# A change to a kernel

A Trainium2 kernel in Tile for eight cores. Each change is traced through the code before it is run; then its result is given, and at the end why.

## The inputs

From the reference program:

~~~python
D_MODEL = 1024
BATCH = 1
SEQ = 2048
DEPTH = 1
D_MIX = D_MODEL
D_CONV = D_MIX // 2
CONV_GROUPS = 8
CONV_GROUP_DIM = D_CONV // CONV_GROUPS
CONV_K_MIX = 3
DN_HEADS = 4
DN_HEAD_DIM = (D_MIX - D_CONV) // DN_HEADS
DN_QK = DN_HEADS * DN_HEAD_DIM
DN_V = DN_HEADS * DN_HEAD_DIM
CONV_K_QKV = 4
CHUNK = 64
FFN_HIDDEN = ((8 * D_MODEL // 3 + 255) // 256) * 256
N_MOD = 6
EPS = 1e-6
P_IN = 3 * D_CONV + 2 * DN_QK + 2 * DN_V + 2 * DN_HEADS
kernel_name = 'hybrid_conv_deltanet_adaln_layer'
_drawn_inputs = setup_float32
def setup_float32(seed: int = 0) -> dict:
    key = jax.random.key(0)
    ks = jax.random.split(key, 20)
    f32 = jnp.float32
    L, D = DEPTH, D_MODEL
    def normal(k, shape, scale):
        return jax.random.normal(k, shape, f32) * scale
    dt = jnp.exp(jax.random.uniform(ks[12], (L, DN_HEADS), f32) * (math.log(0.1) - math.log(0.001)) + math.log(0.001))
    return {
        'x': normal(ks[0], (BATCH, SEQ, D), 1.0),
        'c': normal(ks[1], (BATCH, D), 1.0),
        'w_ada': normal(ks[2], (L, D, N_MOD * D), 0.5 * D ** -0.5),
        'b_ada': normal(ks[3], (L, N_MOD * D), 0.02),
        'w_ada_final': normal(ks[4], (D, 2 * D), 0.5 * D ** -0.5),
        'b_ada_final': normal(ks[5], (2 * D,), 0.02),
        'g_norm_mix': 1.0 + normal(ks[6], (L, D), 0.1),
        'g_norm_ffn': 1.0 + normal(ks[7], (L, D), 0.1),
        'g_norm_final': 1.0 + normal(ks[8], (D,), 0.1),
        'w_in': normal(ks[9], (L, D, P_IN), D ** -0.5),
        'conv_w_mix': normal(ks[10], (L, CONV_K_MIX, D_CONV), CONV_K_MIX ** -0.5),
        'conv_w_qkv': normal(ks[11], (L, CONV_K_QKV, 2 * DN_QK + DN_V), CONV_K_QKV ** -0.5),
        'a_log': jnp.log(jax.random.uniform(ks[13], (L, DN_HEADS), f32, minval=1.0, maxval=16.0)),
        'dt_bias': dt + jnp.log(-jnp.expm1(-dt)),
        'g_conv_out': 1.0 + normal(ks[14], (L, D_CONV), 0.1),
        'g_dn_out': 1.0 + normal(ks[15], (L, DN_HEAD_DIM), 0.1),
        'w_out': normal(ks[16], (L, D_MIX, D), D_MIX ** -0.5),
        'w_gate_up': normal(ks[17], (L, D, 2 * FFN_HIDDEN), D ** -0.5),
        'w_down': normal(ks[18], (L, FFN_HIDDEN, D), FFN_HIDDEN ** -0.5),
    }
def setup_float32(seed=0):
    import zlib
    import numpy as np
    out = dict(_drawn_inputs(seed))
    spreads = {}
    factors = {'a_log': 11.51,
     'g_conv_out': 3.069,
     'g_dn_out': 4.508,
     'g_norm_ffn': 2.769,
     'dt_bias': 2.739}
    for name, (base, spread) in spreads.items():
        noise = np.random.default_rng([zlib.crc32(name.encode()), seed]).standard_normal(out[name].shape)
        drawn = base * np.exp(spread * noise) if base else spread * noise
        out[name] = jnp.asarray(drawn.astype(out[name].dtype))
    for name, factor in factors.items():
        out[name] = (out[name] * factor).astype(out[name].dtype)
    return out
def setup_inputs():
    return {k: jnp.asarray(v).astype(jnp.bfloat16) for k, v in setup_float32(0).items()}
~~~

## The kernel

This version passes the check below. Parts that the changes do not touch are left out, as marked.

~~~python
import concourse.bass as bass
import concourse.tile as tile
from concourse import mybir
from concourse.replica_groups import get_cc_xor_peer_info
BF = mybir.dt.bfloat16
F32 = mybir.dt.float32
ACT = mybir.ActivationFunctionType
ALU = mybir.AluOpType
GROUPS = [list(range(8))]
P = 128
D = 1024
TOK = 256
HB = 260
EPS = 1e-6
NHID = 22
LNEXP = "natural_log_exp_and_others"
SILU = "silu_and_others"
EXP = "exp_and_others"
def input_shard_spec():
    return {}
def kernel(tc, ins, outs):
    nc = tc.nc
    cst_cm = tc.tile_pool(name="cst", bufs=1)
    wp_cm = tc.tile_pool(name="wp", bufs=8)
    ps_cm = tc.psum_pool(name="ps", bufs=2)
    with cst_cm as cst, wp_cm as wp, ps_cm as ps, tc.manual_schedule():
        body(tc, nc, ins, outs, cst, wp, ps)
def body(tc, nc, ins, outs, cst, wp, ps):
# ... lines 29 to 31 left out
    sub, act_, vec, pool, pe = nc.sync, nc.scalar, nc.vector, nc.gpsimd, nc.tensor
    def bank(tag, nm="bk"):
        return ps.tile([P, 512], F32, tag=tag, bufs={"pp": 2, "pd": 4, "po": 2}[tag], name=nm)
    wide = [False, 0]
    def pproj():
        wide[1] += 1
        return bank("po" if wide[0] and wide[1] % 2 else "pp", "pp")
    def pd():
        return bank("pd", "pd")
    def po():
        return bank("po", "po")
    def pt(tag="pd"):
        return ps.tile([P, 1024], BF, tag=tag, bufs={"pp": 2, "pd": 4}[tag], name="pt")
    def mm(o, l, r, start, stop):
        return pe.matmul(o, lhsT=l, rhs=r, start=start, stop=stop)
    def after(inst, dep):
        tc.add_manual_dep(
            inst.ins,
            dep.ins.name,
            mybir.DependencyInfo(mybir.DependencyClass.Sync, mybir.DependencyReason.DATA),
            reason="keep the DMA queues short ahead of an exchange",
        )
    streams = []
    def fill(n=1):
        while n > 0 and streams:
            try:
                next(streams[0])
                n -= 1
            except StopIteration:
                streams.pop(0)
    def finish(gen):
        if gen in streams:
            streams.remove(gen)
            for _ in gen:
                pass
    def add(gen):
        streams.append(gen)
        return gen
    e1_cm = tc.tile_pool(name="e1", bufs=1)
    e1 = e1_cm.__enter__()
    c_rows = cst.tile([8, P], BF, name="c_rows")
# ... lines 73 to 75 left out
    xs = cst.tile([P, 2, D], BF, name="xs")
    xv = x[0, bass.ds(pid * 256, 256), :].rearrange("(t p) d -> p t d", p=P)
    wa = wp.tile([P, 8, 256], BF, tag="wc", name="wa")
    sub.dma_start(out=wa[:], in_=wada[:, bass.ds(pid * 256, 256)].rearrange("(k p) c -> p k c", p=P))
    sub.dma_start(out=xs[:, 0, :], in_=xv[:, 0, :])
    act_.preload_act_table_set(LNEXP)
    xh = e1.tile([4, D], BF, tag="lr", name="xh")
    sub.dma_start(out=xh[:], in_=x[0, bass.ds((pid * 256 + 2044) % 2048, 4), :])
    sub.dma_start(out=xs[:, 1, :], in_=xv[:, 1, :])
    bA = e1.tile([1, 256], BF, name="bA")
    sub.dma_start(out=bA[:], in_=ins["b_ada"][0:1, bass.ds(pid * 256, 256)])
    prm = e1.tile([56, P], BF, name="prm")
    prm2 = e1.tile([25, P], BF, name="prm2")
    sub.dma_start(out=prm[48:56, :], in_=ins["g_norm_mix"][0].rearrange("(f p) -> f p", p=P))
    sub.dma_start(out=prm[0:48, :], in_=ins["conv_w_qkv"][0].rearrange("j (f p) -> (j f) p", p=P))
    def wtile(nm, pool_=None):
        return (pool_ or wp).tile([P, 8, 512], BF, tag="wc", name=nm)
    def wload(t, src, lo=0, hi=512):
        return sub.dma_start(out=t[:, :, lo:hi], in_=src[:, lo:hi].rearrange("(k p) c -> p k c", p=P))
    wk = wtile("wk")
    wload(wk, w_in[0, :, 2048:2560], 0, 256)
    alog = e1.tile([P, 4], BF, name="alog")
    dtb = e1.tile([P, 4], BF, name="dtb")
    wab = e1.tile([P, 8, 8], BF, name="wab")
# ... lines 100 to 102 left out
    ones_b = e1.tile([P, P], BF, name="ones_b")
    pool.memset(ones_b[:], 1.0)
    ident = cst.tile([P, P], BF, name="ident")
    pool.affine_select(out=ident[:], in_=ones_b[:], pattern=[[-1, P]], compare_op=ALU.is_equal, fill=0.0, base=0, channel_multiplier=1)
    zer = e1.tile([P, 512], BF, name="zer")
    vec.memset(zer[:], 0.0)
    eps_t = cst.tile([P, 1], F32, name="eps_t")
    pool.memset(eps_t[:], EPS)
    eps2_t = cst.tile([P, 1], F32, name="eps2_t")
    pool.memset(eps2_t[:], EPS * EPS * P)
    nhalf = cst.tile([P, 8], F32, name="nhalf")
    pool.memset(nhalf[:], -0.5)
    grp = e1.tile([P, P], BF, name="grp")
    pool.memset(grp[:], 0.0)
    pool.memset(grp[0:64, 0:64], 1.0 / 64)
    pool.memset(grp[64:128, 64:128], 1.0 / 64)
    m_incl = e1.tile([P, P], BF, name="m_incl")
    pool.affine_select(out=m_incl[:], in_=ones_b[:], pattern=[[1, P]], compare_op=ALU.is_ge, fill=0.0, base=0, channel_multiplier=-1)
    m_gt = e1.tile([P, P], BF, name="m_gt")
    pool.affine_select(out=m_gt[:], in_=ones_b[:], pattern=[[-1, P]], compare_op=ALU.is_gt, fill=0.0, base=0, channel_multiplier=1)
    m_strict = e1.tile([P, P], BF, name="m_strict")
    pool.tensor_tensor(out=m_strict[:], in0=m_incl[:], in1=ident[:], op=ALU.subtract)
    flagtab = e1.tile([P, 8], F32, name="flagtab")
    pool.memset(flagtab[:], 1.0)
    pool.memset(flagtab[:, 0:1], 0.0)
    def keep_warm(n):
        wps = po()
        for _ in range(n):
            mm(wps[:], ident[:], zer[:], True, True)
    gA = e1.tile([P, 8, 2], F32, name="gA")
# ... lines 133 to 136 left out
    cse = e1.tile([P, 8], F32, name="cse")
    act_.activation(cse[:], tp[:, 0:8], ACT.Exp, scale=-1.0)
    vec.tensor_scalar(out=cse[:], in0=cse[:], scalar1=1.0, scalar2=None, op0=ALU.add)
    vec.reciprocal(out=cse[:], in_=cse[:])
    act_cols = e1.tile([P, 8], BF, name="act_cols")
    vec.tensor_tensor(out=act_cols[:], in0=cse[:], in1=tp[:, 0:8], op=ALU.mult)
    flag = e1.tile([P, 1], F32, name="flag")
    vec.tensor_copy(out=flag[:], in_=flagtab[:, bass.ds(pid, 1)])
# ... lines 145 to 150 left out
    colA = e1.tile([P, 2], F32, name="colA")
    xss = [e1.tile([P, 1], F32, name=f"xss{t}") for t in range(2)]
    xr = [e1.tile([P, 1], F32, name=f"xr{t}") for t in range(2)]
    junk = cst.tile([P, D], BF, name="junk")
    xn = e1.tile([P, 2, D], BF, tag="xnwu", name="xn")
    xT = e1.tile([P, 8, TOK], BF, tag="gb", name="xT")
    cols = e1.tile([P, 56], F32, name="cols")
    colsb = e1.tile([P, 56], BF, name="colsb")
    cols2 = cst.tile([P, 25], F32, name="cols2")
    def x_norm(t):
        act_.activation(junk[:], xs[:, t, :], ACT.Square, accum_out=xss[t][:])
        act_.activation(xr[t][:], xss[t][:], ACT.Ln, scale=1.0 / D, bias=eps_t[:])
        act_.activation(xr[t][:], xr[t][:], ACT.Exp, scale=-0.5)
    def x_scale(t):
        vec.tensor_scalar(out=xn[:, t, :], in0=xs[:, t, :], scalar1=xr[t][:], scalar2=None, op0=ALU.mult)
    def x_transpose(t):
        for half in range(2):
            tp = pt()
            for k in range(4):
                pe.transpose(tp[:, k * P : (k + 1) * P], xn[:, t, (half * 4 + k) * P : (half * 4 + k + 1) * P], ident[:])
            o_ = xT[:, half * 4 : half * 4 + 4, t * P : (t + 1) * P]
            tv = tp[:, 0:512].rearrange("p (k n) -> p k n", n=P)
            if half == 0:
                vec.tensor_copy(out=o_, in_=tv)
            else:
                act_.copy(out=o_, in_=tv)
    x_norm(0)
    hx = pt("pp")
    for k in range(8):
        pe.transpose(hx[:, k * 4 : (k + 1) * 4], xh[:, k * P : (k + 1) * P], ident[0:4, 0:4])
    xhs = e1.tile([P, 8, 4], BF, name="xhs")
    xhq = e1.tile([P, 8, 4], BF, name="xhq")
    rh = e1.tile([P, 4], F32, name="rh")
    vec.tensor_copy(out=colA[:], in_=pr[:, 0:2])
# ... lines 185 to 188 left out
    vec.tensor_copy(out=xhs[:], in_=hx[:, 0:32].rearrange("p (k n) -> p k n", n=4))
    vec.tensor_tensor(out=xhq[:], in0=xhs[:], in1=xhs[:], op=ALU.mult)
# ... lines 191 to 200 left out
    colsk = e1.tile([P, 48], BF, name="colsk")
    vec.tensor_copy(out=cols[:], in_=tpc[:, 0:56])
    vec.tensor_copy(out=colsb[:], in_=tpc[:, 0:56])
    vec.tensor_scalar(out=colsk[:], in0=tpc[:, 0:48], scalar1=0.5, scalar2=None, op0=ALU.mult)
# ... lines 205 to 207 left out
    xhn = e1.tile([P, 8, 4], F32, name="xhn")
    vec.tensor_tensor(out=xhn[:], in0=xhs[:], in1=rh[:].unsqueeze(1).to_broadcast([P, 8, 4]), op=ALU.mult)
    keep_warm(5)
    nA = e1.tile([P, 4], F32, name="nA")
    act_.activation(nA[:], alog[:], ACT.Exp)
    G1 = e1.tile([P, 8], F32, name="G1")
    S1 = gA[:, 0:4, :].rearrange("p r j -> p (r j)")
    vec.scalar_tensor_tensor(out=G1[:], in0=gA[:, 4:8, :].rearrange("p r j -> p (r j)"), scalar=1.0, in1=cols[:, 48:56], op0=ALU.add, op1=ALU.mult)
    hT = e1.tile([P, 8, HB], BF, name="hT")
# ... lines 217 to 221 left out
    hh = e1.tile([P, 8, 4], F32, name="hh")
    vec.scalar_tensor_tensor(out=hh[:], in0=xhn[:], scalar=flag[:], in1=G1[:].unsqueeze(2).to_broadcast([P, 8, 4]), op0=ALU.mult, op1=ALU.mult)
    vec.scalar_tensor_tensor(out=hT[:, :, 0:4], in0=S1.unsqueeze(2).to_broadcast([P, 8, 4]), scalar=flag[:], in1=hh[:], op0=ALU.mult, op1=ALU.add)
    diag = e1.tile([P, 12, 4, P], BF, tag="big", name="diag")
    dmix = e1.tile([P, 3, P], BF, name="dmix")
    qcols = colsb[:, 0:48].rearrange("p (j f) -> p f j", f=12)
    kcols = colsk[:].rearrange("p (j f) -> p f j", f=12)
    def mkdiag(f, eng):
        eng.tensor_tensor(out=diag[:, f], in0=ident[:].unsqueeze(1).to_broadcast([P, 4, P]), in1=(kcols if 4 <= f < 8 else qcols)[:, f, :].unsqueeze(2).to_broadcast([P, 4, P]), op=ALU.mult)
    ident4 = e1.tile([P, 4, P], BF, name="ident4")
    pool.tensor_copy(out=ident4[:], in_=ident[:].unsqueeze(1).to_broadcast([P, 4, P]))
    for f in (4, 5, 6, 7):
        mkdiag(f, pool)
    def fh(ap, i, half=0):
        b = 1 << i
        return ap.rearrange("p (n w) -> p n w", w=2 * b)[:, :, half * b : (half + 1) * b]
    def fh4(ap, i, half=0):
        b = 1 << i
        return ap.rearrange("p h (n w) -> p h n w", w=2 * b)[:, :, :, half * b : (half + 1) * b]
    blkt = e1.tile([P, P], BF, name="blkt")
    blk = [ident[:]]
    off = 0
    for i in range(6):
# ... lines 245 to 247 left out
        src = blk[-1].rearrange("p (n w) -> p n w", w=2)
        pool.tensor_tensor(out=dst, in0=src[:, :, 0], in1=src[:, :, 1], op=ALU.add)
        blk.append(dst)
    TU = [e1.tile([P, 2, 4, P], BF, name=f"TU{t}") for t in range(2)]
    U = [TU[t][:, 1] for t in range(2)]
    Xt = [[TU[t][:, 0]] + [e1.tile([P, 4, P], BF, tag=f"x{t}_{i}", name=f"X{t}_{i}")[:] for i in range(1, 7)] for t in range(2)]
    for t in range(2):
        for a in range(2):
            pool.tensor_copy(out=TU[t][:, a], in_=ident4[:])
    for i in range(1, 7):
        for t in range(2):
            pool.tensor_copy(out=Xt[t][i], in_=ident4[:])
    after(wload(wk, w_in[0, :, 2048:2560], 256, 512), sentA)
    sub.dma_start(out=prm2[0:12, :], in_=ins["conv_w_mix"][0].rearrange("j (f p) -> (j f) p", p=P))
# ... lines 262 to 268 left out
    wb1 = wp.tile([P, 8, 256], BF, tag="wc", name="wb1")
    sub.dma_start(out=wb1[:], in_=ins["w_ada_final"][:, bass.ds(pid * 256, 256)].rearrange("(k p) c -> p k c", p=P))
    bB = e1.tile([1, 768], BF, name="bB")
    sub.dma_start(out=bB[:, 0:512], in_=ins["b_ada"][0:1, bass.ds(pid * 512 + 2048, 512)])
    sub.dma_start(out=bB[:, 512:768], in_=ins["b_ada_final"][:].unsqueeze(0)[:, bass.ds(pid * 256, 256)])
    wq = wtile("wq")
    wload(wq, w_in[0, :, 1536:2048])
# ... lines 276 to 283 left out
    gfin = cst.tile([P, D], BF, name="gfin")
    sub.dma_start(out=gfin[:], in_=ins["g_norm_final"][:].partition_broadcast(P))
    wo = []
    for n in range(2):
        wo.append(wtile(f"wo{n}"))
        wload(wo[n], ins["w_out"][0, :, n * 512 : (n + 1) * 512])
    pab = pd()
    for t in range(2):
# ... lines 292 to 294 left out
    asb = e1.tile([P, 2, 4], F32, name="asb")
    vec.tensor_tensor(out=asb[:], in0=abv[:, :, 0:4], in1=dtb[:].unsqueeze(1).to_broadcast([P, 2, 4]), op=ALU.add)
    nab = e1.tile([P, 2, 4], F32, name="nab")
    vec.scalar_tensor_tensor(out=nab[:], in0=asb[:], scalar=-1.0, in1=asb[:], op0=ALU.mult, op1=ALU.min)
    beta = e1.tile([P, 2, 4], F32, name="beta")
    act_.activation(beta[:], abv[:, :, 4:8], ACT.Exp, scale=-1.0)
    act_.activation(nab[:], nab[:], ACT.Exp)
    up1 = e1.tile([P, 2, 4], F32, name="up1")
    um1 = e1.tile([P, 2, 4], F32, name="um1")
    lnu = e1.tile([P, 2, 4], F32, name="lnu")
    tiny = e1.tile([P, 2, 4], F32, name="tiny")
    vec.tensor_scalar(out=up1[:], in0=nab[:], scalar1=1.0, scalar2=None, op0=ALU.add)
    act_.activation(lnu[:], up1[:], ACT.Ln)
    act_.preload_act_table_set(EXP)
    vec.tensor_scalar(out=um1[:], in0=up1[:], scalar1=-1.0, scalar2=None, op0=ALU.add)
    vec.scalar_tensor_tensor(out=tiny[:], in0=um1[:], scalar=0.0, in1=nab[:], op0=ALU.is_equal, op1=ALU.mult)
    vec.tensor_scalar(out=um1[:], in0=um1[:], scalar1=1e-30, scalar2=None, op0=ALU.max)
    vec.reciprocal(out=um1[:], in_=um1[:])
    vec.tensor_tensor(out=um1[:], in0=um1[:], in1=nab[:], op=ALU.mult)
    vec.tensor_tensor(out=um1[:], in0=um1[:], in1=lnu[:], op=ALU.mult)
    vec.tensor_tensor(out=nab[:], in0=um1[:], in1=tiny[:], op=ALU.add)
    sp = e1.tile([P, 2, 4], F32, name="sp")
    vec.scalar_tensor_tensor(out=sp[:], in0=asb[:], scalar=0.0, in1=nab[:], op0=ALU.max, op1=ALU.add)
    g = e1.tile([P, 2, 4], F32, name="g")
    vec.scalar_tensor_tensor(out=g[:], in0=sp[:], scalar=-1.0, in1=nA[:].unsqueeze(1).to_broadcast([P, 2, 4]), op0=ALU.mult, op1=ALU.mult)
    gall = e1.tile([P, 2, 8], BF, name="gall")
    gf = g[:].rearrange("p t h -> p (t h)")
    vec.tensor_copy(out=gall[:, 0, :], in_=gf)
    vec.tensor_tensor(out=gall[:, 1, :], in0=gf, in1=gall[:, 0, :], op=ALU.subtract)
    def proj_units(wt, f, evac, lo=0, bk=pproj):
        pp = bk()
        for k in range(8):
            mm(pp[:, 0 : HB - lo], wt[:, k, f * P : (f + 1) * P], hT[:, k, lo:HB], k == 0, k == 7)
            if k == 3:
                yield
        evac(pp)
        yield
    def qkv_proj(wt, nm):
        raw = e1.tile([P, 4, HB], BF, tag="raw", bufs=2, name=nm + "_raw")
        def gen(f):
            def ev(pp):
                if nm != "k" or f < 3:
                    act_.copy(out=raw[:, f, :], in_=pp[:, 0:HB])
                else:
                    vec.tensor_copy(out=raw[:, f, :], in_=pp[:, 0:HB])
            return proj_units(wt, f, ev, bk=po if nm == "k" and f > 1 else pproj)
        return raw, gen
    def qkv_conv(raw, base, o, halved=False):
        for f2 in range(2):
            pc = pproj()
            for fi in range(2):
# ... lines 346 to 348 left out
                if fi == 0:
                    yield
            ov_, pv_ = o[:, f2 * 2 : f2 * 2 + 2, :], pc[:].rearrange("p (f n) -> p f n", n=TOK)
            if halved:
                th = e1.tile([P, 2, TOK], F32, tag=("lr", "xnwu")[f2], name="th")
                act_.activation(th[:], pv_, ACT.Tanh)
                vec.scalar_tensor_tensor(out=ov_, in0=th[:], scalar=1.0, in1=pv_, op0=ALU.add, op1=ALU.mult)
            else:
                act_.activation(ov_, pv_, ACT.Silu)
            yield
    def run(gen):
        for _ in gen:
            pass
    kraw, kgen = qkv_proj(wk, "k")
    kT = e1.tile([P, 4, TOK], BF, name="kT")
    vT = e1.tile([P, 4, TOK], BF, name="vT")
    qT = e1.tile([P, 4, TOK], BF, name="qT")
    run(kgen(0))
    run(kgen(1))
    ed_s = e1.tile([P, 2, 4, P], BF, name="ed_s")
    ed_i = e1.tile([P, 2, 4, P], BF, name="ed_i")
    egrow = e1.tile([P, 2, 4, P], BF, name="egrow")
    def mkrD(t):
        rD = e1.tile([P, 2, 4, P], BF, tag="rD", bufs=2, name=f"rD{t}")
        for hl in range(2):
            vec.tensor_tensor(out=rD[:, hl], in0=m_incl[:].unsqueeze(1).to_broadcast([P, 4, P]), in1=gall[:, hl, t * 4 : t * 4 + 4].unsqueeze(2).to_broadcast([P, 4, P]), op=ALU.mult)
        return rD
    def decay_mm(t, rD):
        pD = pd()
        pG = pd()
        for hl in range(2):
            mm(pD[:], m_gt[:], rD[:, hl].rearrange("p h c -> p (h c)"), hl == 0, hl == 1)
        for hl in range(2):
            mm(pG[:], ones_b[:], rD[:, hl].rearrange("p h c -> p (h c)"), hl == 0, hl == 1)
        act_.activation(ed_i[:, t].rearrange("p h c -> p (h c)"), pD[:], ACT.Exp)
        act_.activation(egrow[:, t].rearrange("p h c -> p (h c)"), pG[:], ACT.Exp)
        vec.tensor_tensor(out=ed_s[:, t], in0=ed_i[:, t], in1=m_strict[:].unsqueeze(1).to_broadcast([P, 4, P]), op=ALU.mult)
    rD0 = mkrD(0)
    run(kgen(2))
    rD1 = mkrD(1)
    run(kgen(3))
    pg = pd()
    for a, mat in enumerate((m_incl, m_gt, ones_b)):
        for hl in range(2):
            mm(pg[:, a * 8 : a * 8 + 8], mat[:], gall[:, hl, :], hl == 0, hl == 1)
    ex = e1.tile([P, 24], F32, name="ex")
    act_.activation(ex[:], pg[:, 0:24], ACT.Exp)
    decay_mm(0, rD0)
    ksq = e1.tile([P, 4, TOK], BF, tag="sq", name="ksq")
    def ksquare(f2):
        sl = kT[:, f2 * 2 : f2 * 2 + 2, :]
        vec.tensor_tensor(out=ksq[:, f2 * 2 : f2 * 2 + 2, :], in0=sl, in1=sl, op=ALU.mult)
    kc = qkv_conv(kraw, 4, kT, halved=True)
    next(kc)
    next(kc)
    ksquare(0)
    decay_mm(1, rD1)
    run(kc)
    ksquare(1)
    act_.preload_act_table_set(SILU)
    vec.tensor_scalar(out=beta[:], in0=beta[:], scalar1=1.0, scalar2=None, op0=ALU.add)
    vec.reciprocal(out=beta[:], in_=beta[:])
    vraw, vgen = qkv_proj(wv, "v")
    run(vgen(0))
    v1 = vgen(1)
    next(v1)
    def sumsq_mm(sq):
        pq = pd()
        for t in range(2):
            for h in range(4):
                i = t * 4 + h
                mm(pq[:, i : i + 1], sq[:, h, t * P : (t + 1) * P], ones_b[:, 0:1], True, True)
        return pq
    pkk = []
    for t in range(2):
# ... lines 424 to 427 left out
        pkk.append(p_)
    run(v1)
    pk = sumsq_mm(ksq)
    ktp = []
# ... lines 432 to 436 left out
    ssk = e1.tile([P, 8], F32, name="ssk")
    rk2 = e1.tile([P, 8], F32, name="rk2")
    mv = e1.tile([P, 2, 4], F32, name="mv")
    rk = e1.tile([P, 2, 4], F32, name="rk")
    nk = e1.tile([P, 2, 4], F32, name="nk")
    av = e1.tile([P, 2, 4], F32, name="av")
    kd = e1.tile([P, 2, 4], F32, name="kd")
    def f8(ap):
        return ap.rearrange("p t h -> p (t h)")
    exI = e1.tile([P, 2, 4, P], BF, name="exI")
    for t in range(2):
        pool.tensor_tensor(out=exI[:, t], in0=ident4[:], in1=ex[:, 16 + t * 4 : 20 + t * 4].unsqueeze(2).to_broadcast([P, 4, P]), op=ALU.mult)
    vec.tensor_scalar(out=ssk[:], in0=pk[:, 0:8], scalar1=EPS, scalar2=None, op0=ALU.add)
    vec.reciprocal(out=rk2[:], in_=ssk[:])
    vec.scalar_tensor_tensor(out=f8(mv[:]), in0=rk2[:], scalar=-1.0, in1=f8(beta[:]), op0=ALU.mult, op1=ALU.mult)
    pool.tensor_tensor(out=f8(rk[:]), in0=ssk[:], in1=nhalf[:], op=ALU.pow)
    for f in (8, 9, 10, 11):
        mkdiag(f, pool)
    M = e1.tile([P, 2, 4, P], BF, tag="M", name="M")
    for t in range(2):
        for h in range(4):
            vec.scalar_tensor_tensor(out=M[:, t, h, :], in0=pkk[t][:, h * P : (h + 1) * P], scalar=mv[:, t, h : h + 1], in1=ed_s[:, t, h, :], op0=ALU.mult, op1=ALU.mult)
    XR = e1.tile([P, 2, 4, 2 * P], BF, name="XR")
    kdec = e1.tile([P, 2, 4, P], BF, name="kdec")
    ktok = e1.tile([P, 2, 4, P], BF, name="ktok")
    for t in range(2):
        act_.copy(out=ktok[:, t].rearrange("p h c -> p (h c)"), in_=ktp[t][:, 0:512])
    run(vgen(2))
    run(vgen(3))
    exn = e1.tile([P, 8], F32, name="exn")
    vec.tensor_scalar(out=exn[:], in0=ex[:, 0:8], scalar1=-1.0, scalar2=None, op0=ALU.mult)
    def gen_v():
        yield from qkv_conv(vraw, 8, vT)
    gB = cst.tile([P, 8, 6], F32, name="gB")
    rows = {}
    colB = e1.tile([P, 6], F32, name="colB")
    def gen_vtok():
        tp = pt("pp")
        pe.transpose(tp[:, 0:25], prm2[:], ident[0:25, 0:25])
        vec.tensor_copy(out=cols2[:], in_=tp[:, 0:25])
        for j in range(3):
            pool.tensor_scalar(out=dmix[:, j, :], in0=ident[:], scalar1=cols2[:, j * 4 + 3 : j * 4 + 4], scalar2=None, op0=ALU.mult)
        for t in range(2):
            tp = pt("pp")
            for h in range(4):
                pe.transpose(tp[:, h * P : (h + 1) * P], vT[:, h, t * P : (t + 1) * P], ident[:])
            vec.tensor_tensor(out=XR[:, t, :, P : 2 * P], in0=tp[:, 0:512].rearrange("p (h c) -> p h c", c=P), in1=nk[:, t, :].unsqueeze(2).to_broadcast([P, 4, P]), op=ALU.mult)
            yield
    def gen_B():
        pB = pproj()
        for j in range(6):
            w_, c_ = (wb0, j) if j < 4 else (wb1, j - 4)
            for k in range(8):
                mm(pB[:, j : j + 1], w_[:, k, c_ * P : (c_ + 1) * P], act_cols[:, k : k + 1], k == 0, False)
            mm(pB[:, j : j + 1], bB[:, j * P : (j + 1) * P], ones_b[0:1, 0:1], False, True)
            if j % 2 == 1 and j < 5:
                yield
        vec.tensor_copy(out=colB[:], in_=pB[:, 0:6])
        with tc.collective(replica_groups=GROUPS, shared_outs=[gB[:]], sems=1) as cc:
            inc = cc.remote_dma_broadcast_einops(gB[:], colB[:], remote_sem=cc.sems[0], repeat="R p f -> S p R f")
            cc.wait_inc(cc.sems[0], inc, acquire=[gB[:]])
        yield
    G2 = cst.tile([P, 8], F32, name="G2")
    S2 = cst.tile([P, 8], F32, name="S2")
    def gen_B2():
        gbb = e1.tile([P, 48], BF, name="gbb")
        vec.tensor_copy(out=gbb[:], in_=gB[:].rearrange("p r j -> p (r j)"))
        tB = pt("pp")
        pe.transpose(tB[0:48, 0:P], gbb[:], ident[:])
        gbr = e1.tile([48, P], BF, name="gbr")
        vec.tensor_copy(out=gbr[:], in_=tB[0:48, 0:P])
        vec.scalar_tensor_tensor(out=G2[:].rearrange("p (r j) -> p r j", j=4), in0=gB[:, 4:6, 0:4], scalar=1.0, in1=cols2[:, 12:20].rearrange("p (r j) -> p r j", j=4), op0=ALU.add, op1=ALU.mult)
        vec.tensor_copy(out=S2[:].rearrange("p (r j) -> p r j", j=4), in_=gB[:, 2:4, 0:4])
        gd = nc.dram_tensor("mod_rows", [8, 768], BF)
        sub.dma_start(out=gd[:, :].rearrange("r (b p) -> (r b) p", p=P), in_=gbr[:])
        for nm in ("gm", "gf", "so", "go"):
            rows[nm] = cst.tile([P, D], BF, name="row_" + nm)
        for nm, blocks in (
            ("gm", [(0, 0, 0, 512), (512, 1, 0, 512)]),
            ("gf", [(0, 6, 0, 512), (512, 7, 0, 512)]),
            ("so", [(r * 256, r, 512, 256) for r in range(4)]),
            ("go", [((r - 4) * 256, r, 512, 256) for r in range(4, 8)]),
        ):
            for dst, r, src, n in blocks:
                sub.dma_start(out=rows[nm][:, dst : dst + n], in_=gd[r, src : src + n].partition_broadcast(P))
        yield
    qraw, qgen = qkv_proj(wq, "q")
    qsq = e1.tile([P, 4, TOK], BF, tag="sq", name="qsq")
    qdT = e1.tile([P, 2, 4, P], BF, name="qdT")
    attT = e1.tile([P, 2, 4, P], BF, name="attT")
    def q_conv(f):
        qa = e1.tile([P, TOK], F32, tag="qa", bufs=2, name="qa")
        vec.tensor_scalar(out=qa[:], in0=qraw[:, f, 1 : 1 + TOK], scalar1=cols[:, f : f + 1], scalar2=None, op0=ALU.mult)
        for j in range(1, 4):
            vec.scalar_tensor_tensor(out=qa[:], in0=qraw[:, f, 1 + j : 1 + j + TOK], scalar=cols[:, j * 12 + f : j * 12 + f + 1], in1=qa[:], op0=ALU.mult, op1=ALU.add)
        silus.append(lambda: act_.activation(qT[:, f, :], qa[:], ACT.Silu))
    def gen_q():
        for f in range(4):
            yield from qgen(f)
            lagged.append(lambda f=f: q_conv(f))
    def gen_q2():
        for t in range(2):
            vec.tensor_tensor(out=qdT[:, t], in0=qT[:, :, t * P : (t + 1) * P], in1=egrow[:, t], op=ALU.mult)
        for t in range(2):
            pkq = pd()
            for h in range(4):
                mm(pkq[:, h * P : (h + 1) * P], kT[:, h, t * P : (t + 1) * P], qT[:, h, t * P : (t + 1) * P], True, True)
            vec.tensor_tensor(out=attT[:, t], in0=pkq[:].rearrange("p (h c) -> p h c", c=P), in1=ed_i[:, t], op=ALU.mult)
            yield
    zT = e1.tile([P, 4, TOK], BF, tag="xnwu", name="zT")
    def gen_z():
        for f in range(4):
            yield from proj_units(wz, f, lambda pp: act_.activation(zT[:, f, :], pp[:, 0:TOK], ACT.Silu), lo=4)
    yT = cst.tile([P, 8, TOK], BF, name="yT")
    ya = [None, None]
    def gen_conv():
        ysq = [None, None]
        def ya_norm(f2):
            pn = pproj()
            mm(pn[:], grp[:], ysq[f2][:].rearrange("p f n -> p (f n)"), True, True)
            rr = e1.tile([P, 2, TOK], BF, tag="rrb", name="rrb")
            lr = e1.tile([P, 512], F32, tag="lr", name="lr")
            act_.activation(lr[:], pn[:], ACT.Ln, bias=eps_t[:])
            act_.activation(rr[:].rearrange("p f n -> p (f n)"), lr[:], ACT.Exp, scale=-0.5)
            yield
            for fi in range(2):
                f = f2 * 2 + fi
                vec.scalar_tensor_tensor(out=yT[:, f, :], in0=ya[f2][:, fi, :], scalar=cols2[:, 20 + f : 21 + f], in1=rr[:, fi, :], op0=ALU.mult, op1=ALU.mult)
        for f in range(4):
            gcs = e1.tile([P, HB], BF, tag="gcs", bufs=2, name="gcs")
            us = e1.tile([P, HB], BF, tag="us", bufs=2, name="us")
            acc = e1.tile([P, TOK], F32, tag="acc", bufs=2, name="acc")
            yield from proj_units(wgc, f, lambda pp: act_.copy(out=gcs[:], in_=pp[:, 0:HB]))
            if f == 3:
                yn = ya_norm(0)
                next(yn)
            yield from proj_units(whc, f, lambda pp: vec.tensor_tensor(out=us[:], in0=pp[:, 0:HB], in1=gcs[:], op=ALU.mult))
            if f % 2 == 0:
                ya[f // 2] = e1.tile([P, 2, TOK], BF, tag=f"x{f // 2}_4", name=f"ya{f // 2}")
            yo = ya[f // 2][:, f % 2, :]
            if f < 3:
                act_.activation(acc[:], us[:, 2 : 2 + TOK], ACT.Copy, scale=cols2[:, f : f + 1])
                gb = proj_units(wgb, f, lambda pp: vec.tensor_tensor(out=yo, in0=pp[:, 0:TOK], in1=acc[:], op=ALU.mult), lo=4)
                next(gb)
                yield
                for j in (1, 2):
                    vec.scalar_tensor_tensor(out=acc[:], in0=us[:, 2 + j : 2 + j + TOK], scalar=cols2[:, j * 4 + f : j * 4 + f + 1], in1=acc[:], op0=ALU.mult, op1=ALU.add)
                yield from gb
            else:
                gbs = e1.tile([P, TOK], BF, tag="gcs", bufs=2, name="gbs")
                yield from proj_units(wgb, f, lambda pp: act_.copy(out=gbs[:], in_=pp[:, 0:TOK]), lo=4)
                pc = pproj()
                for j in range(3):
                    mm(pc[:, 0:TOK], dmix[:, j, :], us[:, 2 + j : 2 + j + TOK], j == 0, j == 2)
                vec.tensor_tensor(out=yo, in0=pc[:, 0:TOK], in1=gbs[:], op=ALU.mult)
                yield
            if f % 2 == 1:
                ysq[f // 2] = e1.tile([P, 2, TOK], BF, tag=f"x{f // 2}_5", name="ysq")
                vec.tensor_tensor(out=ysq[f // 2][:], in0=ya[f // 2][:], in1=ya[f // 2][:], op=ALU.mult)
            if f == 3:
                run(yn)
        run(ya_norm(1))
    gq = add(gen_q())
    gv = add(gen_v())
    gb_ = gen_B()
    gvt = gen_vtok()
    gz = gen_z()
    gc_ = gen_conv()
    def gen_mid():
        for g in (gb_, gc_, gb_, gc_, gb_, gc_, gvt, gc_, gc_, gc_, gvt, gc_, gc_, gc_, gc_, gc_, gc_):
            next(g)
            yield
        run(gvt)
        run(gen_B2())
    gm_ = add(gen_mid())
    add(gz)
    def key_masks():
        for t in range(2):
            vec.tensor_tensor(out=ed_i[:, t], in0=ed_i[:, t], in1=m_incl[:].unsqueeze(1).to_broadcast([P, 4, P]), op=ALU.mult)
    def key_scales():
        vec.tensor_tensor(out=nk[:], in0=rk[:], in1=ssk[:].rearrange("p (t h) -> p t h", h=4), op=ALU.mult)
        vec.tensor_tensor(out=av[:], in0=rk[:], in1=beta[:], op=ALU.mult)
        vec.tensor_tensor(out=f8(kd[:]), in0=f8(rk[:]), in1=ex[:, 8:16], op=ALU.mult)
        for t in range(2):
            pool.tensor_tensor(out=kdec[:, t], in0=ktok[:, t], in1=kd[:, t, :].unsqueeze(2).to_broadcast([P, 4, P]), op=ALU.mult)
            pool.tensor_tensor(out=ed_i[:, t], in0=ed_i[:, t], in1=rk[:, t, :].unsqueeze(2).to_broadcast([P, 4, P]), op=ALU.mult)
            pool.tensor_tensor(out=XR[:, t, :, 0:P], in0=ktok[:, t], in1=exn[:, t * 4 : t * 4 + 4].unsqueeze(2).to_broadcast([P, 4, P]), op=ALU.mult)
    T = [TU[0][:, 0], TU[1][:, 0]]
    lagged = []
    wide[0] = True
    silus = []
    for i in range(7):
        b = 1 << i
        nb = P // (2 * b)
        for t in range(2):
# ... lines 632 to 635 left out
            vec.copy_predicated(
                out=fh4(Xt[t][i], i),
                mask=second.unsqueeze(1).to_broadcast([P, 4, nb, b]),
                data=px[:, 0:256].rearrange("p (h n w) -> p h n w", h=4, w=b),
            )
# ... lines 641 to 650 left out
        if lagged and i > 0:
            lagged.pop(0)()
        fill(2)
        for t in range(2):
            X = Xt[t][i]
# ... lines 656 to 661 left out
                mm(pu[:, 256 + h * 64 : 256 + (h + 1) * 64], X[:, h, :], fh(ident[:] if i == 0 else U[t][:, h, :], i, 1), True, True)
            if both:
                base = fh4(T[t], i)
                lst = list(base.ap)
                o_ = bass.AP(base.tensor, base.offset, [lst[0], (512 + b, 2), (2 * b, 4 * nb), (1, b)])
                act_.copy(out=o_, in_=pu[:].rearrange("p (a m w) -> p a m w", a=2, w=b))
            else:
                act_.copy(out=fh4(U[t], i, 1), in_=pu[:, 256:512].rearrange("p (h n w) -> p h n w", h=4, w=b))
        fill(2)
    finish(gm_)
    while lagged:
        lagged.pop(0)()
    while silus:
        silus.pop(0)()
    g2 = gen_q2()
    WUt = [e1.tile([P, 4, 2 * P], BF, tag="rD", bufs=2, name=f"WU{t}") for t in range(2)]
    gbuf = e1.tile([P, 8, 1024], BF, tag="gb", name="gbuf")
    cmP = tc.collective(replica_groups=GROUPS, shared_outs=[gbuf[:]], sems=1)
    ccP = cmP.__enter__()
    def wu(t):
        for h2 in range(2):
            pw = pd()
            for hi in range(2):
                h = h2 * 2 + hi
                mm(pw[:, hi * 256 : (hi + 1) * 256], U[t][:, h, :], XR[:, t, h, :], True, True)
            for hi in range(2):
                h = h2 * 2 + hi
                if h2 == 0:
                    act_.activation(WUt[t][:, h, :], pw[:, hi * 256 : (hi + 1) * 256], ACT.Copy, scale=av[:, t, h : h + 1])
                else:
                    vec.tensor_scalar(out=WUt[t][:, h, :], in0=pw[:, hi * 256 : (hi + 1) * 256], scalar1=av[:, t, h : h + 1], scalar2=None, op0=ALU.mult)
    wu(0)
    wu(1)
    Pa = e1.tile([P, 4, P], BF, name="Pa")
    Qa = e1.tile([P, 4, P], BF, name="Qa")
    PbT = e1.tile([P, 4, P], BF, name="PbT")
    fill(2)
    pP, pQ = pd(), pd()
    for h in range(4):
        mm(pP[:, h * P : (h + 1) * P], kdec[:, 0, h, :], WUt[0][:, h, 0:P], True, True)
    vec.tensor_tensor(out=Pa[:].rearrange("p h c -> p (h c)"), in0=pP[:], in1=exI[:, 0].rearrange("p h c -> p (h c)"), op=ALU.add)
    for h in range(4):
        mm(pQ[:, h * P : (h + 1) * P], kdec[:, 0, h, :], WUt[0][:, h, P:], True, True)
    for h in range(4):
        mm(pb[:, h * P : (h + 1) * P], WUt[1][:, h, 0:P], kdec[:, 1, h, :], False, h == 3)
    act_.copy(out=PbT[:].rearrange("p h c -> p (h c)"), in_=pb[:])
    act_.copy(out=Qa[:].rearrange("p h c -> p (h c)"), in_=pQ[:])
    fill(2)
    send = e1.tile([P, 4, 2 * P], BF, tag="send", name="send")
    ppt = pd()
    for h in range(4):
        mm(ppt[:, h * P : (h + 1) * P], Pa[:, h, :], PbT[:, h, :], True, True)
    act_.copy(out=send[:, :, 0:P], in_=ppt[:].rearrange("p (h c) -> p h c", c=P))
    pqq = pd()
    for h in range(4):
        mm(pqq[:, h * P : (h + 1) * P], PbT[:, h, :], Qa[:, h, :], True, False)
        mm(pqq[:, h * P : (h + 1) * P], kdec[:, 1, h, :], WUt[1][:, h, P:], False, True)
    vec.tensor_copy(out=send[:, :, P : 2 * P], in_=pqq[:].rearrange("p (h c) -> p h c", c=P))
    inc = ccP.remote_dma_broadcast_einops(gbuf[:], send[:].rearrange("p h c -> p (h c)"), remote_sem=ccP.sems[0], repeat="R p f -> S p R f")
    ccP.wait_inc(ccP.sems[0], inc, acquire=[gbuf[:]])
    cmP.__exit__(None, None, None)
    def fold_o(n, k2):
        pool.tensor_tensor(out=wo[n][:, k2 * 2 : k2 * 2 + 2, :], in0=wo[n][:, k2 * 2 : k2 * 2 + 2, :], in1=rows["gm"][:, n * 512 : (n + 1) * 512].unsqueeze(1).to_broadcast([P, 2, 512]), op=ALU.mult)
    RT = [e1.tile([P, 4, P], BF, tag=f"x{t}_1", name=f"RT{t}") for t in range(2)]
    RPT = e1.tile([P, 4, P], BF, tag="x0_2", name="RPT")
    o_ps = [po(), po()]
    def gen_R():
        act_.activation(qsq[:], qT[:], ACT.Square, scale=0.128)
        for t in range(2):
            pr = pd()
            for h in range(4):
                mm(pr[:, h * P : (h + 1) * P], WUt[t][:, h, 0:P], attT[:, t, h, :], True, True)
            vec.tensor_tensor(out=RT[t][:].rearrange("p h c -> p (h c)"), in0=qdT[:, t].rearrange("p h c -> p (h c)"), in1=pr[:], op=ALU.add)
        yield
        for t in range(2):
            for h in range(4):
                mm(o_ps[t][:, h * P : (h + 1) * P], WUt[t][:, h, P:], attT[:, t, h, :], h == 0, False)
            yield
        prp = pd()
        for h in range(4):
            mm(prp[:, h * P : (h + 1) * P], Pa[:, h, :], RT[1][:, h, :], True, True)
        act_.copy(out=RPT[:].rearrange("p h c -> p (h c)"), in_=prp[:])
        for h in range(4):
            mm(o_ps[1][:, h * P : (h + 1) * P], Qa[:, h, :], RT[1][:, h, :], False, False)
        yield
    gR = gen_R()
    streams.remove(gz)
    def gen_mix():
        for g in (g2, g2, gz, gz, gz, gz, gR, gc_, gc_, gR, gc_, gc_, gR, gc_, gc_, gR):
            next(g)
            yield
        act_.preload_act_table_set(LNEXP)
    Sall = e1.tile([P, 8, 4, P], BF, tag="big", name="Sall")
    pool.memset(Sall[:, 0], 0.0)
    for k2 in range(4):
        for n in range(2):
            fold_o(n, k2)
    add(gen_mix())
    add(gc_)
    fill(17)
    gv4 = gbuf[:].rearrange("p r (h c) -> p r h c", c=2 * P)
    first = act_.copy(out=Sall[:, 1], in_=gv4[:, 0, :, P : 2 * P])
    wgu = ins["w_gate_up"][0]
    gus = []
    def gu_load(c):
        wt = wp.tile([P, 8, 2, 256], BF, tag="wc", name=f"gu{c}")
        for z in range(2):
            ld = sub.dma_start(out=wt[:, :, z, :], in_=wgu[:, z * 2816 + c * 256 : z * 2816 + (c + 1) * 256].rearrange("(k p) c -> p k c", p=P))
            if c == 0:
                after(ld, first)
        gus.append(wt)
    for c in range(6):
        gu_load(c)
    for i in range(1, 7):
        src = gv4[:, 0, :, P : 2 * P] if i == 1 else Sall[:, i]
        for h2 in range(2):
            pS = pd()
            for hi in range(2):
                h = h2 * 2 + hi
                mm(pS[:, hi * P : (hi + 1) * P], gv4[:, i, h, 0:P], src[:, h, :], True, True)
            pv = pS[:, 0:256].rearrange("p (h c) -> p h c", c=P)
            vec.tensor_tensor(out=Sall[:, i + 1, h2 * 2 : h2 * 2 + 2, :], in0=pv, in1=gv4[:, i, h2 * 2 : h2 * 2 + 2, P : 2 * P], op=ALU.add)
            if h2 == 0:
                fill(1)
    S = Sall[:, bass.ds(pid, 1)].rearrange("p o h c -> p (o h) c")
    for t in range(2):
# ... lines 788 to 791 left out
    oz = [e1.tile([P, 4, P], BF, tag=f"x{t}_6", name=f"oz{t}") for t in range(2)]
# ... lines 793 to 795 left out
    py = [[pd(), pd()], [pd(), pd()]]
    for t in range(2):
        vec.scalar_tensor_tensor(out=oz[t][:], in0=o_ps[t][:].rearrange("p (h c) -> p h c", c=P), scalar=cols2[:, 24:25], in1=zT[:, :, t * P : (t + 1) * P], op0=ALU.mult, op1=ALU.mult)
    def out_x(t):
        for n in range(2):
            mm(py[t][n][:], ident[:], xs[:, t, n * 512 : (n + 1) * 512], True, False)
    def out_k(t, ks):
        for n in range(2):
            for k in ks:
                mm(py[t][n][:], yT[:, k, t * P : (t + 1) * P], wo[n][:, k, :], False, k == 7)
    out_x(0)
    finish(gc_)
    out_x(1)
    for t in range(2):
        p_ = pproj()
        mm(p_[:].rearrange("p (h c) -> p h c", c=P), ones_b[:], qsq[:, :, t * P : (t + 1) * P], True, False)
        mm(p_[:], ones_b[:], osq[t], False, True)
        pss.append(p_)
    out_k(0, (0, 1))
    out_k(0, (2, 3))
    for t in range(2):
        lr = e1.tile([P, 512], F32, tag="lr", name="lro")
        rr = e1.tile([P, 4, P], BF, tag=f"x{t}_3", name="rro")
        act_.activation(lr[:], pss[t][:], ACT.Ln, scale=1.0 / P, bias=eps2_t[:])
        act_.activation(rr[:].rearrange("p h c -> p (h c)"), lr[:], ACT.Exp, scale=-0.5)
        vec.tensor_tensor(out=yT[:, 4:8, t * P : (t + 1) * P], in0=oz[t][:], in1=rr[:], op=ALU.mult)
    act_.preload_act_table_set(SILU)
    out_k(1, (0, 1))
    e1_cm.__exit__(None, None, None)
    l1_cm = tc.tile_pool(name="l1", bufs=1, reuse_waits="tile")
    l1 = l1_cm.__enter__()
    x1 = l1.tile([P, 2, D], F32, name="x1")
    h2T = l1.tile([P, 8, TOK], BF, name="h2T")
    s1 = l1.tile([P, 2, 2], F32, name="s1")
    r1 = l1.tile([P, 2], F32, name="r1")
    RD = D ** -0.5
    def out_sq(t):
        for n in range(2):
            act_.activation(junk[:, n * 512 : (n + 1) * 512], py[t][n][:], ACT.Square, scale=RD, accum_out=s1[:, t, n : n + 1])
    xbs = []
    def norm2a(t):
        vec.scalar_tensor_tensor(out=r1[:, t : t + 1], in0=s1[:, t, 0:1], scalar=EPS, in1=s1[:, t, 1:2], op0=ALU.add, op1=ALU.add)
        pool.tensor_tensor(out=r1[:, t : t + 1], in0=r1[:, t : t + 1], in1=nhalf[:, 0:1], op=ALU.pow)
        xb = l1.tile([P, D], BF, tag="xb", bufs=2, name="xb")
        act_.activation(xb[:, 0:512], py[t][0][:], ACT.Copy, scale=r1[:, t : t + 1])
        vec.tensor_scalar(out=xb[:, 512:1024], in0=py[t][1][:], scalar1=r1[:, t : t + 1], scalar2=None, op0=ALU.mult)
        xbs.append(xb)
    TB = (0, 1, 0, 1, 0, 1, 0, 0)
    TP = (0, 0, 1, 1, 2, 2, 3, 4)
    def norm2b(t):
        xb = xbs[t]
        tps = [pt("pp"), pt("pp")]
        for k in range(8):
            pe.transpose(tps[TB[k]][:, TP[k] * P : (TP[k] + 1) * P], xb[:, k * P : (k + 1) * P], ident[:])
        for k in range(8):
            o_ = h2T[:, k, t * P : (t + 1) * P]
            tp = tps[TB[k]][:, TP[k] * P : (TP[k] + 1) * P]
            if k % 2 == 0 or k == 7:
                vec.tensor_scalar(out=o_, in0=tp, scalar1=G2[:, k : k + 1], scalar2=S2[:, k : k + 1], op0=ALU.mult, op1=ALU.add)
            else:
                act_.activation(o_, tp, ACT.Identity, scale=G2[:, k : k + 1], bias=S2[:, k : k + 1])
    def gu_mm(bk, i, lo, hi):
        wt = gus[i // 2]
        ci = i % 2
        for z in range(2):
            for k in range(8):
                mm(bk[:, z * 256 + lo : z * 256 + hi], wt[:, k, z, ci * P : (ci + 1) * P], h2T[:, k, lo:hi], k == 0, k == 7)
    NE = 4
    def x1_copy(t):
        for n in range(2):
            sl = x1[:, t, n * 512 : (n + 1) * 512]
            if n == 0:
                act_.copy(out=sl, in_=py[t][n][:])
            else:
                vec.tensor_copy(out=sl, in_=py[t][n][:])
    out_k(0, (4, 5, 6, 7))
    out_sq(0)
    norm2a(0)
    out_k(1, (2, 3, 4, 5, 6, 7))
    x1_copy(0)
    norm2b(0)
    out_sq(1)
    norm2a(1)
    early = [bank(tg) for tg in ("po", "po", "pd", "pd")]
    for i in range(NE):
        gu_mm(early[i], i, 0, 128)
    norm2b(1)
    x1_copy(1)
    for i in range(NE):
        gu_mm(early[i], i, 128, 256)
    acts = l1.tile([P, NHID, TOK], BF, name="acts")
    wdn = ins["w_down"][0]
    wd = []
    def wd_load(c):
        nk_ = 4 if c < 5 else 2
        t_ = l1.tile([P, 4, D], BF, name=f"wd{c}")
        sub.dma_start(out=t_[:, 0:nk_, :], in_=wdn[c * 512 : c * 512 + nk_ * P, :].rearrange("(k p) n -> p k n", p=P))
        wd.append(t_)
# ... lines 894 to 897 left out
    oall = [l1.tile([P, 8, D], BF, name=f"oall{t}") for t in range(2)]
# ... lines 899 to 902 left out
    for i in range(NHID):
# ... lines 904 to 908 left out
        sg = l1.tile([P, TOK], BF, tag="sg", bufs=3, name="sg")
        act_.activation(sg[:], bk[:, 0:256], ACT.Silu)
        vec.tensor_tensor(out=acts[:, i, :], in0=bk[:, 256:512], in1=sg[:], op=ALU.mult)
        if i == 5:
            vec.scalar_tensor_tensor(out=rows["go"][:], in0=rows["go"][:], scalar=1.0, in1=gfin[:], op0=ALU.add, op1=ALU.mult)
        want = 0 if i < 10 else min(NHID, (i - 9) * 2)
        while folded < want:
            c, k = folded // 4, folded % 4
            vec.tensor_tensor(out=wd[c][:, k, :], in0=wd[c][:, k, :], in1=rows["gf"][:], op=ALU.mult)
            folded += 1
    ccO.wait_entry_barrier(synchronizes=[oall[0][:], oall[1][:]])
    s2 = l1.tile([P, 2, 3], F32, name="s2")
    r2 = l1.tile([P, 2], F32, name="r2")
# ... lines 922 to 937 left out
    for t in range(2):
        zt = l1.tile([P, D], BF, tag="zt", bufs=2, name="zt")
        pieces = [(0, 512), (512, 1024)] if t == 0 else [(0, 512), (512, 768), (768, 1024)]
        for n, (lo, hi) in enumerate(pieces):
            pdn = pd()
            for i in range(NHID):
# ... lines 944 to 946 left out
            act_.activation(junk[:, lo:hi], sl, ACT.Square, scale=RD, accum_out=s2[:, t, n : n + 1])
            vec.tensor_tensor(out=zt[:, lo:hi], in0=sl, in1=rows["go"][:, lo:hi], op=ALU.mult)
            if n == 1 and t == 1:
                vec.tensor_tensor(out=s2[:, t, 0:1], in0=s2[:, t, 0:1], in1=s2[:, t, 1:2], op=ALU.add)
        last = len(pieces) - 1
        vec.scalar_tensor_tensor(out=r2[:, t : t + 1], in0=s2[:, t, 0:1], scalar=EPS, in1=s2[:, t, last : last + 1], op0=ALU.add, op1=ALU.add)
        pool.tensor_tensor(out=r2[:, t : t + 1], in0=r2[:, t : t + 1], in1=nhalf[:, 0:1], op=ALU.pow)
        fin = l1.tile([P, D], BF, tag="fin", bufs=2, name="fin")
        for n in range(2):
            sl = slice(n * 512, (n + 1) * 512)
            vec.scalar_tensor_tensor(out=fin[:, sl], in0=zt[:, sl], scalar=r2[:, t : t + 1], in1=rows["so"][:, sl], op0=ALU.mult, op1=ALU.add)
        if t == 0:
            ship(0, [(0, D)], ccO.sems[0:1], fin)
# ... lines 960 to 964 left out
~~~

## The check

Each version is built for the chip and then run in the instruction-level simulator with its race detector on. The run must end, and the outputs must be finite and agree with the reference within bounds. A version can fail by a data race, a semaphore race, a deadlock, NaN or inf, wrong values, a read of memory that it has not written, or a refusal by the build. The simulator fills memory that was never written with NaN and refuses most reads of bytes that still belong to an earlier tile. Tile gives a tile its slot at its first write; tiles of one tag take their slots in the order in which the code first writes them, while other ready work may be reordered; a deadlock over slots is found when the kernel is built. The race detector takes semaphore waits and drains, with what follows from them, as order. Queue order serves between TensorE's matmuls and transposes, except in the row-tile case below; on another engine it does not order a compute instruction's write after an earlier compute instruction's read, whatever the distance. It also counts as data races, when nothing orders them, two engines on one PSUM bank and 32-partition quadrant, reads included; two matmuls from different row tiles of one tiling mode into one bank and quadrant; and two Pool instructions in which different Q7 cores both read or both write the same 16 partitions, the cores being counted from each operand's start partition. A wait on an engine's compute instruction covers its earlier compute instructions. Most reads of SBUF or PSUM bytes last written under another tensor's name are refused, padding included.

## Change 1, to the kernel above

~~~diff
--- before.py
+++ after.py
@@ -532,8 +532,12 @@
         silus.append(lambda: act_.activation(qT[:, f, :], qa[:], ACT.Silu))
     def gen_q():
         for f in range(4):
-            yield from qgen(f)
+            g = qgen(f)
+            next(g)
+            yield
+            next(g)
             lagged.append(lambda f=f: q_conv(f))
+            yield
     def gen_q2():
         for t in range(2):
             vec.tensor_tensor(out=qdT[:, t], in0=qT[:, :, t * P : (t + 1) * P], in1=egrow[:, t], op=ALU.mult)
@@ -567,9 +571,6 @@
             us = e1.tile([P, HB], BF, tag="us", bufs=2, name="us")
             acc = e1.tile([P, TOK], F32, tag="acc", bufs=2, name="acc")
             yield from proj_units(wgc, f, lambda pp: act_.copy(out=gcs[:], in_=pp[:, 0:HB]))
-            if f == 3:
-                yn = ya_norm(0)
-                next(yn)
             yield from proj_units(whc, f, lambda pp: vec.tensor_tensor(out=us[:], in0=pp[:, 0:HB], in1=gcs[:], op=ALU.mult))
             if f % 2 == 0:
                 ya[f // 2] = e1.tile([P, 2, TOK], BF, tag=f"x{f // 2}_4", name=f"ya{f // 2}")
@@ -583,31 +584,33 @@
                     vec.scalar_tensor_tensor(out=acc[:], in0=us[:, 2 + j : 2 + j + TOK], scalar=cols2[:, j * 4 + f : j * 4 + f + 1], in1=acc[:], op0=ALU.mult, op1=ALU.add)
                 yield from gb
             else:
+                yn = ya_norm(0)
+                next(yn)
                 gbs = e1.tile([P, TOK], BF, tag="gcs", bufs=2, name="gbs")
                 yield from proj_units(wgb, f, lambda pp: act_.copy(out=gbs[:], in_=pp[:, 0:TOK]), lo=4)
                 pc = pproj()
                 for j in range(3):
                     mm(pc[:, 0:TOK], dmix[:, j, :], us[:, 2 + j : 2 + j + TOK], j == 0, j == 2)
                 vec.tensor_tensor(out=yo, in0=pc[:, 0:TOK], in1=gbs[:], op=ALU.mult)
-                yield
             if f % 2 == 1:
                 ysq[f // 2] = e1.tile([P, 2, TOK], BF, tag=f"x{f // 2}_5", name="ysq")
                 vec.tensor_tensor(out=ysq[f // 2][:], in0=ya[f // 2][:], in1=ya[f // 2][:], op=ALU.mult)
             if f == 3:
                 run(yn)
+                yield
         run(ya_norm(1))
-    gq = add(gen_q())
-    gv = add(gen_v())
+    gq = gen_q()
+    gv = gen_v()
     gb_ = gen_B()
     gvt = gen_vtok()
     gz = gen_z()
     gc_ = gen_conv()
     def gen_mid():
-        for g in (gb_, gc_, gb_, gc_, gb_, gc_, gvt, gc_, gc_, gc_, gvt, gc_, gc_, gc_, gc_, gc_, gc_):
+        for g in (gq, gq, gq, gq, gq, gb_, gq, gb_, gq, gb_, gq, gv, gv, gv, gv, gc_, gc_, gc_, gvt, gc_, gc_, gvt, gc_, gb2, gc_, gc_, gc_, gc_, gc_, gc_):
             next(g)
             yield
         run(gvt)
-        run(gen_B2())
+    gb2 = gen_B2()
     gm_ = add(gen_mid())
     add(gz)
     def key_masks():
@@ -668,6 +671,8 @@
             else:
                 act_.copy(out=fh4(U[t], i, 1), in_=pu[:, 256:512].rearrange("p (h n w) -> p h n w", h=4, w=b))
         fill(2)
+    def fold_o(n, k2):
+        pool.tensor_tensor(out=wo[n][:, k2 * 2 : k2 * 2 + 2, :], in0=wo[n][:, k2 * 2 : k2 * 2 + 2, :], in1=rows["gm"][:, n * 512 : (n + 1) * 512].unsqueeze(1).to_broadcast([P, 2, 512]), op=ALU.mult)
     finish(gm_)
     while lagged:
         lagged.pop(0)()
@@ -690,6 +695,8 @@
                     act_.activation(WUt[t][:, h, :], pw[:, hi * 256 : (hi + 1) * 256], ACT.Copy, scale=av[:, t, h : h + 1])
                 else:
                     vec.tensor_scalar(out=WUt[t][:, h, :], in0=pw[:, hi * 256 : (hi + 1) * 256], scalar1=av[:, t, h : h + 1], scalar2=None, op0=ALU.mult)
+    fold_o(0, 0)
+    fold_o(1, 0)
     wu(0)
     wu(1)
     Pa = e1.tile([P, 4, P], BF, name="Pa")
@@ -720,8 +727,6 @@
     inc = ccP.remote_dma_broadcast_einops(gbuf[:], send[:].rearrange("p h c -> p (h c)"), remote_sem=ccP.sems[0], repeat="R p f -> S p R f")
     ccP.wait_inc(ccP.sems[0], inc, acquire=[gbuf[:]])
     cmP.__exit__(None, None, None)
-    def fold_o(n, k2):
-        pool.tensor_tensor(out=wo[n][:, k2 * 2 : k2 * 2 + 2, :], in0=wo[n][:, k2 * 2 : k2 * 2 + 2, :], in1=rows["gm"][:, n * 512 : (n + 1) * 512].unsqueeze(1).to_broadcast([P, 2, 512]), op=ALU.mult)
     RT = [e1.tile([P, 4, P], BF, tag=f"x{t}_1", name=f"RT{t}") for t in range(2)]
     RPT = e1.tile([P, 4, P], BF, tag="x0_2", name="RPT")
     o_ps = [po(), po()]
@@ -747,20 +752,21 @@
     gR = gen_R()
     streams.remove(gz)
     def gen_mix():
-        for g in (g2, g2, gz, gz, gz, gz, gR, gc_, gc_, gR, gc_, gc_, gR, gc_, gc_, gR):
+        for n, g in enumerate((g2, g2, gz, gz, gz, gz, gR, gc_, gc_, gR, gc_, gc_, gR, gc_, gc_, gR, gc_)):
+            if n == 13:
+                act_.preload_act_table_set(LNEXP)
             next(g)
             yield
-        act_.preload_act_table_set(LNEXP)
     Sall = e1.tile([P, 8, 4, P], BF, tag="big", name="Sall")
     pool.memset(Sall[:, 0], 0.0)
-    for k2 in range(4):
+    for k2 in range(1, 4):
         for n in range(2):
             fold_o(n, k2)
     add(gen_mix())
     add(gc_)
-    fill(17)
+    fill(18)
     gv4 = gbuf[:].rearrange("p r (h c) -> p r h c", c=2 * P)
-    first = act_.copy(out=Sall[:, 1], in_=gv4[:, 0, :, P : 2 * P])
+    first = vec.tensor_copy(out=Sall[:, 1], in_=gv4[:, 0, :, P : 2 * P])
     wgu = ins["w_gate_up"][0]
     gus = []
     def gu_load(c):
@@ -804,15 +810,14 @@
             for k in ks:
                 mm(py[t][n][:], yT[:, k, t * P : (t + 1) * P], wo[n][:, k, :], False, k == 7)
     out_x(0)
+    out_x(1)
     finish(gc_)
-    out_x(1)
     for t in range(2):
         p_ = pproj()
         mm(p_[:].rearrange("p (h c) -> p h c", c=P), ones_b[:], qsq[:, :, t * P : (t + 1) * P], True, False)
         mm(p_[:], ones_b[:], osq[t], False, True)
         pss.append(p_)
-    out_k(0, (0, 1))
-    out_k(0, (2, 3))
+    out_k(0, (0, 1, 2, 3))
     for t in range(2):
         lr = e1.tile([P, 512], F32, tag="lr", name="lro")
         rr = e1.tile([P, 4, P], BF, tag=f"x{t}_3", name="rro")
@@ -820,7 +825,6 @@
         act_.activation(rr[:].rearrange("p h c -> p (h c)"), lr[:], ACT.Exp, scale=-0.5)
         vec.tensor_tensor(out=yT[:, 4:8, t * P : (t + 1) * P], in0=oz[t][:], in1=rr[:], op=ALU.mult)
     act_.preload_act_table_set(SILU)
-    out_k(1, (0, 1))
     e1_cm.__exit__(None, None, None)
     l1_cm = tc.tile_pool(name="l1", bufs=1, reuse_waits="tile")
     l1 = l1_cm.__enter__()
@@ -871,7 +875,7 @@
     out_k(0, (4, 5, 6, 7))
     out_sq(0)
     norm2a(0)
-    out_k(1, (2, 3, 4, 5, 6, 7))
+    out_k(1, (0, 1, 2, 3, 4, 5, 6, 7))
     x1_copy(0)
     norm2b(0)
     out_sq(1)
~~~

### Trace

1. The diff, hunk by hunk.
 - `gen_q`: drives each `qgen(f)` by hand and appends `q_conv` before its second yield (`lagged`, `qraw`).
 - `gen_conv`: `ya_norm(0)` starts after the whc unit instead of before it. The f = 3 yield moves behind `run(yn)` (tags `lr`, `rrb`, `x1_5`).
 - `gq`, `gv` and `gb2` become parts of `gen_mid`, whose list grows to 30 entries.
 - `fold_o` is defined earlier, and k2 = 0 is folded on Pool before `wu`.
 - `gen_mix` has one more `gc_`, LNEXP preloads at n = 13, and `fill(18)` replaces `fill(17)`.
 - `first` becomes a VectorE copy.
 - `out_x(1)`, `out_k(0, ...)` and `out_k(1, ...)` move or merge (`py`, `yT`, `wo`).

2. Are the generator counts still right? `proj_units` yields twice, so `gen_q` yields 8 times. The list holds `gq` 5+1+1+1 = 8 times. `gb_` yields after j = 1, after j = 3 and after the collective: 3 yields, 3 entries. `gv` yields 4 times, 4 entries. `gvt` yields 2, 2 entries. `gb2` yields 1, 1 entry. `gc_` appears 12 times, as before. No `next` inside `gen_mid` meets StopIteration. `gb2`, `lagged` and `silus` are bound before the first `fill` runs the body.

3. Do the lagged convolutions keep their timing? Each printed round has two `fill(2)`, the pop standing before the first. The new appends fall at fills 2, 4, 7 and 11 (rounds 0, 0, 1, 2). The old ones fell at 3, 5, 7 and 9 (rounds 0, 1, 1, 2). Pops at i = 1, 2, 3, 4 take f = 0, 1, 2, 3 in both versions. `qa` has two buffers for four tiles, so its release by `silus` matters; lines 641 to 650 are left out and may pop them, but the append order they see is the same per round.

4. Is anything read before its writer in `gen_mid`? `gv` ends at entry 15, having written `vT`. `gvt` first runs at entry 19, which is fill 19; the old first run was 8+4+7 = 19. So whatever hidden call of `key_scales` writes `nk` precedes it equally. The second `gvt` moves from fill 23 to 22, behind the first, which already read `nk`.
 `cols2` is written at entry 19. The first reader in `gen_conv` is the `acc` activation in the fifth `gc_` advance, entry 21. `gb2` at entry 24 reads `gB` (acquired at entry 10) and `cols2`. Each writer stands first in the code, and Tile draws the waits.

5. Could `ya[0]` take `x0_4` while X0_4 is live? Its first write is the sixth `gc_` advance, now entry 23; the old one was fill 22. Fill 23 is in round 5, after the reads of `Xt[0][4]` in round 4. `ysq[0]` on `x0_5` comes in advance 13, in `gen_mix`, after all seven rounds. Both slots are free by then.

6. PSUM slots with `pB` held from entry 6 to 10: the q unit for f = 2 evacuates at entry 7, the f = 3 unit allocates at entry 9. At most two banks are open, which fits even `pp` alone. At `gvt` one whc or wgb bank is held, and `pt("pp")` needs one slot at a time, each released by a VectorE copy. TensorE never waits on a release that is queued behind it. The interleaved accumulations sit in separate banks, so one start flag does not clear another's bits; within `pB` the columns are completed one after another, and the Trainium skill's "PSUM — Partial Sum Buffer" says a start clears bits and not data.
 Both `po` slots go to `o_ps` later, so `wide` must be reset in unseen lines. The `pproj` calls after `o_ps` existed before too.

7. Does `streams.remove(gz)` still find `gz`, with the right count left? The printed loop makes 28 fills against 30 entries; `finish(gm_)` drains the rest. Then `fill(2)` twice gives `gz` four advances and `gen_mix` the other four, total 8.

8. `gen_conv` from advance 13: f = 2 takes 13 to 18; f = 3 takes 19 and 20 (wgc), 21 and 22 (whc), 23 (`ya_norm(0)` and first gbs half), 24 (evacuation), 25 (`pc`, `ysq[1]`, `run(yn)`), 26 ends with `ya_norm(1)`. `gen_mix` makes 13 to 19 in 17 yields. `fill(18)` ends `gen_mix` and makes advance 20. Six `fill(1)` make 21 to 26; the last pops `gc_`. Is `finish(gc_)` then an error? It tests `if gen in streams`, so it does nothing, and `yT[:, 0:4]` has been written in code before `out_k`.

9. `lr` and `rrb` have one buffer. `ya_norm(0)` writes both at advance 23 and its last `rr` read is in 25; `ya_norm(1)` first writes at 26. `lro` follows. Order of first writes is unchanged.
 Activation tables: index 13 stands after the last `gz` Silu, and the first Ln is advance 23. SILU is preloaded again after the `lro` Exp. No Silu is printed in between.

10. Could the early Pool folds block the exchange? `fold_o(0, 0)` needs `wo` and `rows["gm"]`, created by `finish(gm_)` at the latest. The row DMAs queue on `sub` behind the weight loads. Some `wc` loads are in left-out lines. On the printed names wa, wk, wv, wb0, wb1 and wq are all consumed by the end of `gq`, `gb_` and the v projection, before the folds, so `wo` can obtain slots without later Pool work. `gB` needs only earlier sends of every core. No cycle appears. Each (n, k2) pair is folded once: k2 = 0 early, 1 to 3 later, all before `out_k`.

11. `first`: VectorE reads `gbuf` and writes `Sall[:, 1]`, both bf16 SBUF with equal shapes; `first.ins` still feeds `after`. The acquire of `gbuf` precedes it. `diag`'s last readers are in `gv`, well before `Sall` takes tag `big`.

12. `py`: `out_x(1)` starts both banks with True, and k = 0..7 follow with False in `out_k(1, ...)`, stop at 7. `out_sq(1)` and `x1_copy(1)` come after it. `yT`, `wo` and `xs` are outside `e1`, so the reads after `e1_cm.__exit__` touch live tiles. ScalarE reads only `py[0]` banks while TensorE writes `py[1]`, so the bank rule is kept.

13. Weighing: no fault followed from a printed line. The riskiest new access is the early `fold_o(0, 0)` on `rows["gm"]` and `wo`; it closes because `finish(gm_)` runs `gb2` first and the wanted slots are released by earlier work. The residue is the unseen reset of `wide` and the unseen loads. The forecast is a pass.

Verdict before the run: it passes the check (chance of passing: 83 in 100).

### Result

The version passed the check.

## Why change 1 passed

A near version read memory that it had not written, or went out of bounds:

~~~text
concourse.bass_interp.WorkerFailure: Worker process crashed during simulation: 1 (exit code 1), 2 (exit code 1), 3 (exit code 1), 4 (exit code 1), 5 (exit code 1), 6 (exit code 1), 7 (exit code 1), 8 (exit code 1)
Worker 1 raised RuntimeError: Attempt to read data for sbuf tensor qT_432 (id: 95) accessed memory that's uninitialized
(The other workers' errors are in this exception's `raised`, and on stderr.)
~~~

From that version to this one:

~~~diff
--- before.py
+++ after.py
@@ -533,6 +533,10 @@
     def gen_q():
         for f in range(4):
-            yield from qgen(f)
+            g = qgen(f)
+            next(g)
+            yield
+            next(g)
             lagged.append(lambda f=f: q_conv(f))
+            yield
     def gen_q2():
         for t in range(2):
~~~

The easiest place to break is the count of advances of `gq`. `qgen(f)` yields twice, so `gen_q` has eight yields, and the `gen_mid` list holds `gq` eight times. Nothing else advances it: it is no longer in `streams`, and `finish(gm_)` drains only `gm_`. The rule comes from the code: statements after a generator's last yield run only on one more `next`.

In the passing version `lagged.append(lambda f=f: q_conv(f))` stands between `next(g)` and the closing `yield`, so the eighth advance (list entry 11) appends f = 3. All four `q_conv` calls run, and their `silus` write all four slices of `qT`.

In the near version `yield from qgen(f)` comes first and the append follows its second yield. Appends for f = 0, 1 and 2 run on advances 3, 5 and 7; f = 3 needs a ninth, which never comes. `qT[:, 3, :]` is never written, which ties to the message "sbuf tensor qT_432 ... uninitialized". The reader is not named; likely it is the h = 3 matmul on `qT` in `gen_q2`. The kernel before the change had the same append after the yields, but `add(gen_q())` put it in `streams`, where `fill` advances a generator until StopIteration, and that ran the last append.

On a chip. No chip run of this version is shown, and a pass in the simulator leaves that open.

The trace in hindsight. The forecast was right. Steps 2 and 3 decided it: eight advances in step 2, and appends "at fills 2, 4, 7 and 11" in step 3, which puts the fourth append inside the eighth advance. Neither step says what would happen had the append stayed behind the last yield, so the near fault is closed by count and not named.

Step 13 is false in "`finish(gm_)` runs `gb2` first": `gb2` is entry 24 and the printed loop makes 28 fills, so round 5 runs it; `finish(gm_)` drains entries 29 and 30. The fold still follows it. Step 6 is false in a detail, "each released by a VectorE copy": in `gvt` only the `cols2` slot is read by a copy, and the two later slots are read by the VectorE multiply into `XR`; its conclusion stands.

Steps 3, 4, 6 and 10 lean on left-out lines for the silus, `key_scales`, the reset of `wide` and some weight loads; the pass settles those doubts for the simulator.

To carry over. When a generator moves from a run-to-exhaustion list to a fixed list of `next` calls, count its yields and check that no needed statement stands after the last one.
